# A change to a kernel

A Trainium2 kernel in Tile for eight cores. Each change is traced through the code before it is run; then its result is given, and at the end why.

## The inputs

From the reference program:

~~~python
D_MODEL = 1024
BATCH = 1
SEQ = 256
DEPTH = 2
N_META = 16
Q_BLOCK = 128
N_BRANCH = 4
BRANCH_WIDTH = 512
A_HEADS = 4
A_HEAD_DIM = 64
A_V_DIM = 2 * A_HEAD_DIM
B_HEADS = 4
B_KEY_DIM = 64
B_VAL_DIM = 128
B_GATE_RANK = 16
B_GATE_TAU = 16.0
B_CHUNK = 64
C_HEADS = 4
C_Q_RANK = 256
C_KV_RANK = 128
C_NOPE_DIM = 128
C_ROPE_DIM = 64
C_V_DIM = 128
ROPE_THETA = 10000.0
D_Q_HEADS = 8
D_KV_HEADS = 2
D_HEAD_DIM = 64
WINDOW = 128
N_BUCKETS = 32
MAX_DISTANCE = 128
N_BIAS_COLS = 2 * A_HEADS + D_Q_HEADS
D_FF = 2816
CONV_WIDTH = 3
NORM_EPS = 1e-6
NEG_INF = -1e30
IN_WIDTHS = (
    A_HEADS * 2 * A_HEAD_DIM,
    A_HEADS * 2 * A_HEAD_DIM,
    A_HEADS * A_V_DIM,
    B_HEADS * B_KEY_DIM,
    B_HEADS * B_KEY_DIM,
    B_HEADS * B_VAL_DIM,
    B_HEADS * B_VAL_DIM,
    2 * B_GATE_RANK,
    C_Q_RANK,
    C_KV_RANK,
    C_ROPE_DIM,
    D_Q_HEADS * D_HEAD_DIM,
    D_KV_HEADS * D_HEAD_DIM,
    D_KV_HEADS * D_HEAD_DIM,
    N_BRANCH * D_MODEL,
)
~~~

The reference program's inputs, by name, type and shape, before any split over the cores:

~~~text
x: bfloat16 [1, 256, 1024]
meta_tokens: bfloat16 [16, 1024]
rel_bias_table: bfloat16 [32, 16]
norm_mix_pre: bfloat16 [2, 1024]
norm_mix_post: bfloat16 [2, 1024]
norm_ffn_pre: bfloat16 [2, 1024]
norm_ffn_post: bfloat16 [2, 1024]
w_in: bfloat16 [2, 1024, 8416]
diff_lambda: bfloat16 [2, 4, 64]
diff_subln: bfloat16 [2, 128]
gla_gate_up: bfloat16 [2, 2, 16, 256]
gla_gate_bias: bfloat16 [2, 2, 256]
gla_norm: bfloat16 [2, 128]
mla_q_norm: bfloat16 [2, 256]
mla_w_q_up: bfloat16 [2, 256, 768]
mla_kv_norm: bfloat16 [2, 128]
mla_w_kv_up: bfloat16 [2, 128, 1024]
swa_sinks: bfloat16 [2, 8]
w_branch: bfloat16 [2, 4, 512, 1024]
w_out: bfloat16 [2, 1024, 1024]
ffn_w_up: bfloat16 [2, 1024, 5632]
ffn_conv_w: bfloat16 [2, 3, 5632]
ffn_conv_b: bfloat16 [2, 5632]
ffn_w_down: bfloat16 [2, 2816, 1024]
~~~

## The kernel

This version passes the check below. Parts that the changes do not touch are left out, as marked.

~~~python
import math
import ml_dtypes
import numpy as np
from concourse import mybir
import concourse.bass as bass
A = mybir.ActivationFunctionType
O = mybir.AluOpType
AX = mybir.AxisListType
BF = mybir.dt.bfloat16
F32 = mybir.dt.float32
ALL = [list(range(8))]
T = 272
EPS = 1e-6
NEG = -1e30
LNEXP = "natural_log_exp_and_others"
SYNC = mybir.DependencyInfo(mybir.DependencyClass.Sync, mybir.DependencyReason.DATA)
GELU = "gelu_apprx_tanh_and_others"
KCH = [(0, 128), (128, 128), (256, 16)]
FCH = [(0, 128), (128, 128), (256, 96)]
def input_shard_spec():
    return {}
def _bucket(rel):
    half, max_exact = 16, 8
    ret = np.where(rel > 0, half, 0)
    n = np.abs(rel)
    nf = np.maximum(n, 1).astype(np.float32)
    large = max_exact + (
        np.log(nf / np.float32(max_exact)) / np.float32(math.log(128 / max_exact)) * np.float32(half - max_exact)
    ).astype(np.int32)
    large = np.minimum(large, half - 1)
    return ret + np.where(n < max_exact, n, large)
def _onehots():
    out = np.zeros((33, 544), np.float32)
    for j in range(543):
        rel = j - 271
        out[int(_bucket(np.array(rel))), j] = 1.0
        if abs(rel) > 128:
            out[32, j] = 1.0
    return out
def _rope_table():
    inv = 10000.0 ** (-np.arange(32, dtype=np.float32) / 32)
    ang = np.arange(T, dtype=np.float32)[None, :] * inv[:, None]
    c, s = np.cos(ang), np.sin(ang)
    return np.concatenate([c, c, c, c, -s, s, -s, s], 0).astype(np.float32).reshape(2, 128, T)
def _const_mats():
    ident = np.eye(128, dtype=np.float32)
    anti = ident[::-1]
    return np.concatenate([ident, anti], 1).astype(ml_dtypes.bfloat16)
R_NORM = {"norm_mix_pre": 0, "norm_mix_post": 16, "norm_ffn_pre": 32, "norm_ffn_post": 48}
R_SUB, R_GLA, R_QN, R_KVN = 64, 66, 68, 72
SHARE = {
    "part_rx": "oAD", "la": "qpf", "absx": "qsf", "rt": "hrsA", "sg": "cv10", "ke": "cv11",
    "hrsB": "oA0", "hsqB": "hsqA", "dqt": "aqt", "dkt": "akt", "bqs": "knh", "bks": "knl",
    "kx": "qnh", "glt": "qnl",
    "tg0": "cv00", "tg1": "cv01", "tg2": "cv20", "tg3": "cv21", "PD0": "PA0", "PD1": "PA1", "PC0": "qx",
    "TD00": "TA0", "TD01": "TA1", "TD02": "TA2", "att0": "TC0", "att1": "TC1", "att2": "TC2",
}
def cw_row(l, j):
    return l * 3 + j if j < 3 else 6 + l
def kernel(tc, ins, outs):
    nc = tc.nc
    V, S, G, PE = nc.vector, nc.scalar, nc.gpsimd, nc.tensor
    pid = nc.partition_id()
    with (
        tc.sbuf_pool(name="const", bufs=1) as kp,
        tc.sbuf_pool(name="wts", bufs=1) as wp,
        tc.sbuf_pool(name="act", bufs=1) as ap_,
        tc.psum_pool(name="ps", bufs=1) as pp,
    ):
        _Kernel(tc, ins, outs, nc, V, S, G, PE, pid, kp, wp, ap_, pp).run()
class _Kernel:
    def __init__(self, tc, ins, outs, nc, V, S, G, PE, pid, kp, wp, sp, pp):
        self.__dict__.update(locals())
        self.t1 = pid < 4
    def mm(self, shape=(128, T), dt=F32):
        return self.pp.tile(list(shape), dt, name="mm", tag="mm", bufs=4)
    def w2(self):
        return self.pp.tile([128, 2, 512], F32, name="w2", tag="w2", bufs=2)
    def st(self, name, shape, dt=BF):
        return self.sp.tile(list(shape), dt, name=name, tag=SHARE.get(name, name))
    def open_window(self, t):
        if t is None:
            self.gate_inst = None
            return
        self.gate_inst = self.G.tensor_copy(self.junk[:], t).ins.name
    def ld_after(self, out, in_, **kw):
        d = self.ld(out, in_, **kw)
        if self.gate_inst is not None:
            self.tc.add_manual_dep(d.ins, self.gate_inst, SYNC)
        return d
    def table(self, name):
        self.tc.keep_in_program_order(self.S.preload_act_table_set(name))
    def ld(self, out, in_, eng=None, **kw):
        return (eng or self.nc.sync).dma_start(out=out, in_=in_, **kw)
    def warm(self, p, n):
        for _ in range(n):
            self.PE.matmul(p, lhsT=self.ones[:, 0:128], rhs=self.ones[:], start=True, stop=True)
    def group(self, lhs, rhs, m=128, n=8, out=None, warm=0):
        p = self.mm((m, T)) if out is None else out
        self.warm(p[:], warm)
        for c in range(n):
            self.PE.matmul(p[:], lhsT=lhs(c), rhs=rhs(c), start=(c == 0), stop=(c == n - 1))
        return p
    def constants(self):
        nc, kp = self.nc, self.kp
        V, G, PE, S = self.V, self.G, self.PE, self.S
        ins, pid = self.ins, self.pid
        act = nc.scalar
        rows = kp.tile([128, 128], BF, name="rows")
        V.memset(rows[:], 0.0)
        mats = kp.tile([128, 256], BF, name="mats")
        self.ld(mats[:], nc.inline_tensor(_const_mats(), name="cmats")[:, :], eng=act)
        chunks = lambda t: t[:, :].rearrange("l (c p) -> (l c) p", p=128)
        self.ld(rows[0:16, :], chunks(ins["norm_mix_pre"]), eng=act)
        hrow = kp.tile([34, 1024], BF, name="hrow")
        first = pid < 1
        row = nc.s_assert_within(
            (pid + first) * 34 - 16, 18, 222, skip_runtime_bounds_check_because="pid + first lies in 1..7"
        )
        self.ld(hrow[:], ins["x"][0, bass.ds(row, 34), :], cond=pid >= 1)
        self.ld(hrow[0:16, :], ins["meta_tokens"][:, :], cond=first)
        self.ld(hrow[16:34, :], ins["x"][0, 0:18, :], cond=first)
        self.ident = mats[:, 0:128]
        self.anti = mats[:, 128:256]
        self.ones = kp.tile([128, T], BF, name="ones")
        V.memset(self.ones[:], 1.0)
        self.eps = kp.tile([128, 1], F32, name="eps")
        V.memset(self.eps[:], EPS)
        pt = self.mm((128, 128), BF)
        PE.transpose(pt[:, 0:16], rows[0:16, :], self.ident[0:16, 0:16])
        self.vec = kp.tile([128, 128], F32, name="vec")
        V.tensor_copy(self.vec[:, 0:16], pt[:, 0:16])
        ph = self.mm((128, 8, 34), BF)
        for c in range(8):
            PE.transpose(ph[:, c, :], hrow[:, 128 * c : 128 * c + 128], self.ident[0:34, 0:34])
        self.h = kp.tile([128, 8, 34], F32, name="h")
        V.tensor_copy(self.h[:], ph[:])
    def early_loads(self):
        nc, kp, ins, pid = self.nc, self.kp, self.ins, self.pid
        g, act = nc.gpsimd, nc.scalar
        self.oh = kp.tile([33, 544], BF, name="oh")
        self.ld(self.oh[:], nc.inline_tensor(_onehots().astype(ml_dtypes.bfloat16), name="onehots")[:, :], eng=g)
        self.raw = kp.tile([32, 16], BF, name="tabraw")
        self.ld(self.raw[:], ins["rel_bias_table"][:, :], eng=g)
        rows = self.rows2 = kp.tile([64, 128], BF, name="rows2")
        self.V.memset(rows[:], 0.0)
        chunks = lambda t: t[:, :].rearrange("l (c p) -> (l c) p", p=128)
        self.ld(rows[R_QN - 16 : R_QN - 12, :], chunks(ins["mla_q_norm"]), eng=g)
        self.ld(rows[R_KVN - 16 : R_KVN - 14, :], ins["mla_kv_norm"][:, :], eng=g)
        for n, r in R_NORM.items():
            if r:
                self.ld(rows[r - 16 : r, :], chunks(ins[n]), eng=g)
        self.ld(rows[R_SUB - 16 : R_SUB - 14, :], ins["diff_subln"][:, :], eng=g)
        self.ld(rows[R_GLA - 16 : R_GLA - 14, :], ins["gla_norm"][:, :], eng=g)
        self.skall = kp.tile([128, 2, 16], BF, name="skall")
        self.V.memset(self.skall[:, :, 0:8], NEG)
        for l in range(2):
            self.ld(self.skall[:, l, 8:16], ins["swa_sinks"][l : l + 1, :].broadcast_to([128, 8]), eng=g)
        self.rt = rt = nc.inline_tensor(_rope_table(), name="ropetab")
        self.rope_own = kp.tile([64, 2, 34], F32, name="rope_own")
        self.ld(self.rope_own[:], rt[:, 0:64, bass.ds(pid * 34, 34)].rearrange("s p t -> p s t"))
        self.rowg = kp.tile([2, 2, 64], BF, name="rowg")
        self.ld(self.rowg[:], ins["gla_gate_bias"][:, :, bass.ds((pid % 4) * 64, 64)])
    def bias_tables(self):
        nc, kp = self.nc, self.kp
        V, G, PE, S = self.V, self.G, self.PE, self.S
        ins, pid = self.ins, self.pid
        oh, raw, skall = self.oh, self.raw, self.skall
        pr = self.mm((128, 64), BF)
        PE.transpose(pr[:], self.rows2[:], self.ident[0:64, 0:64])
        V.tensor_copy(self.vec[:, 16:80], pr[:])
        pt = self.mm((128, 2), BF)
        PE.transpose(pt[:], self.rowg[:].rearrange("l d n -> l (d n)"), self.ident[0:2, 0:2])
        self.gb = kp.tile([128, 2], F32, name="gb")
        V.tensor_copy(self.gb[:], pt[:])
        tab = kp.tile([33, 8, 2, 2], BF, name="tab")
        V.memset(tab[:], 0.0)
        V.memset(tab[32:33, 4:8, :, 1], NEG)
        for o in range(2):
            V.tensor_copy(tab[0:32, 0:4, :, o], raw[:, 0:8].rearrange("b (m h) -> b h m", m=2))
            V.tensor_copy(tab[0:32, 4:8, :, o], raw[:, 8:16].rearrange("b (h m) -> b h m", m=2))
        mine = kp.tile([33, 4], BF, name="tabmine")
        V.tensor_copy(mine[:], tab[:].rearrange("b c s o -> b (c s o)")[:, bass.ds(pid * 4, 4)])
        tv = kp.tile([4, 544], BF, name="tv")
        for s in range(2):
            p = self.mm((4, 272))
            PE.matmul(p[:], lhsT=mine[:], rhs=oh[:, 272 * s : 272 * s + 272], start=True, stop=True)
            V.tensor_copy(tv[:, 272 * s : 272 * s + 272], p[:])
        scr = nc.dram_tensor("biasvals", [4, 544], BF)
        self.ld(scr[:, :], tv[:])
        sk = kp.tile([128, 2, 2], BF, name="skb")
        V.tensor_copy(sk[:], skall[:, :, bass.ds(pid * 2, 2)])
        self.nsink = kp.tile([128, 2, 2], F32, name="nsink")
        V.tensor_scalar(self.nsink[:], sk[:], -1.0, None, O.mult)
        self.sink = kp.tile([128, 2, 2], F32, name="sink")
        V.tensor_copy(self.sink[:], sk[:])
        self.Bs = bs = kp.tile([128, 2, 3, T], BF, name="bs")
        def toep(out, row, off, dims):
            b = scr[row, off : off + 1]
            self.ld(out, bass.AP(b.tensor, b.offset, dims))
        for st in range(2):
            toep(bs[:, st, 0:2, 16:T], 2 * st + 1, 32, [[1, 128], [128, 2], [1, 256]])
            toep(bs[:, st, 0:2, 0:16], 2 * st, 16, [[1, 128], [128, 2], [1, 16]])
        toep(bs[0:16, :, 2, 16:T], 1, 16, [[1, 16], [1088, 2], [1, 256]])
        toep(bs[0:16, :, 2, 0:16], 0, 0, [[1, 16], [1088, 2], [1, 16]])
    def late_constants(self):
        nc, kp = self.nc, self.kp
        V, G, PE, S = self.V, self.G, self.PE, self.S
        ins, pid = self.ins, self.pid
        self.rope = kp.tile([128, 2, T], F32, name="rope")
        self.ld_after(self.rope[:], self.rt[:, :, :].rearrange("s p t -> p s t"))
        self.rowsb = rows = kp.tile([8, 2, 352], BF, name="rowsb")
        cw, cb = ins["ffn_conv_w"], ins["ffn_conv_b"]
        o = pid * 352
        self.ld_after(
            rows[0:6], cw[:, :, :].rearrange("l j (g n) -> (l j) g n", g=2)[:, :, bass.ds(o, 352)],
        )
        self.ld_after(rows[6:8], cb[:, :].rearrange("l (g n) -> l g n", g=2)[:, :, bass.ds(o, 352)])
        self.mf = kp.tile([128, T], BF, name="mf")
        self.mb = kp.tile([128, 384], BF, name="mb")
        for t, w, b, cm in ((self.mf, T, 0, -1), (self.mb, 384, 256, 1)):
            G.memset(t[:], 1.0)
            G.affine_select(
                out=t[:], in_=t[:], pattern=[[-cm, w]], compare_op=O.is_ge, fill=0.0, base=b, channel_multiplier=cm
            )
        lamb = kp.tile([128, 2, 2, 2, 64], BF, name="lamb")
        self.ld(
            lamb[:].rearrange("p l a b d -> p (l a b d)"),
            ins["diff_lambda"][:, :, :].rearrange("l f d -> (l f d)").unsqueeze(0).broadcast_to([128, 512]),
        )
        pr = kp.tile([128, 2, 2, 64], F32, name="lampr")
        V.tensor_tensor(pr[:], lamb[:, :, :, 0, :], lamb[:, :, :, 1, :], O.mult)
        ls = kp.tile([128, 2, 2], F32, name="lams")
        V.tensor_reduce(ls[:], pr[:], AX.X, O.add)
        S.activation(ls[:], ls[:], A.Exp)
        self.nlam = kp.tile([128, 2], F32, name="nlam")
        V.tensor_tensor(self.nlam[:], ls[:, :, 1], ls[:, :, 0], O.subtract)
        self.gsub = kp.tile([128, 2], F32, name="gsub")
        for l in range(2):
            li = 0.8 - 0.6 * math.exp(-0.3 * l)
            V.tensor_scalar(self.nlam[:, l : l + 1], self.nlam[:, l : l + 1], -li, None, O.add)
            V.tensor_scalar(self.gsub[:, l : l + 1], self.vec[:, R_SUB + l : R_SUB + l + 1], 1.0 - li, None, O.mult)
    def conv_constants(self):
        nc, kp = self.nc, self.kp
        V, G, PE, S = self.V, self.G, self.PE, self.S
        ins, pid = self.ins, self.pid
        rows = self.rowsb
        pt = self.mm((128, 8, 8), BF)
        for gv in range(2):
            for i, (f0, n) in enumerate(FCH):
                PE.transpose(pt[0:n, gv * 3 + i, :], rows[:, gv, f0 : f0 + n], self.ident[0:8, 0:8])
        self.vecb = kp.tile([128, 8, 8], F32, name="vecb")
        for i in range(3):
            n = FCH[i][1]
            V.tensor_copy(self.vecb[0:n, i : i + 4 : 3, :], pt[0:n, i : i + 4 : 3, :])
    def weights_attn(self, l):
        wp, ins, pid, ld = self.wp, self.ins, self.pid, self.ld_after
        w = ins["w_in"]
        c1, c2 = self.t1, pid >= 4
        h = pid % 4
        W = {}
        def cols(o, n):
            return w[l, :, bass.ds(o, n)].rearrange("(c p) n -> p c n", p=128)
        def t(name, n):
            return wp.tile([128, 8, n], BF, name="%s%d" % (name, l))
        W["qk0"] = t("w_qk0", 256)
        W["v"] = t("w_v", 192)
        W["lat"] = t("w_lat", 512)
        W["bd"] = t("w_bd", 288)
        a, b, v = W["qk0"], W["bd"], W["v"]
        ld(W["lat"][:, :, 0:448], cols(3104, 448), eng=self.nc.scalar if l == 0 else None)
        ld(a[:, :, 0:128], cols(h * 128, 128), cond=c1)
        ld(a[:, :, 0:128], cols(h * 128 + 3552, 128), cond=c2)
        ld(a[:, :, 128:256], cols(h * 128 + 512, 128), cond=c1)
        ld(a[:, :, 128:256], cols(h * 128 + 2560, 128), cond=c2)
        self.swap(W["lat"], 384, 448)
        return W
    def swap(self, t, a, b):
        self.G.tensor_copy(t[:, :, b : b + 32], t[:, :, a + 32 : a + 64])
        self.G.tensor_copy(t[:, :, b + 32 : b + 64], t[:, :, a : a + 32])
    def weights_attn2(self, l, W):
        wp, ins, pid, ld = self.wp, self.ins, self.pid, self.ld_after
        w = ins["w_in"]
        c2, c1 = pid >= 4, self.t1
        h = pid % 4
        b, v = W["bd"], W["v"]
        def cols(o, n):
            return w[l, :, bass.ds(o, n)].rearrange("(c p) n -> p c n", p=128)
        for o in (128, 192):
            ld(b[:, :, o : o + 64], cols((pid % 4) // 2 * 64 + 4064, 64), cond=c2)
        ld(v[:, :, 0:128], cols(h * 128 + 1024, 128), cond=c1)
        ld(v[:, :, 0:128], cols(h * 128 + 2048, 128), cond=c2)
        ld(v[:, :, 128:192], cols((pid % 4) // 2 * 64 + 4192, 64), cond=c2)
        last = ld(b[:, :, 256:288], cols(3072, 32), cond=c2).ins
        ld(b[:, :, 0:64], cols(h * 64 + 1536, 64), cond=c2)
        ld(b[:, :, 64:128], cols(h * 64 + 1792, 64), cond=c2)
        W["qu"] = wp.tile([128, 2, 384], BF, name="w_qu%d" % l)
        ld(
            W["qu"][:, :, 0:192],
            ins["mla_w_q_up"][l, :, bass.ds(h * 192, 192)].rearrange("(c p) n -> p c n", p=128),
        )
        W["kvu"] = wp.tile([128, 256], BF, name="w_kvu", tag="w_kvu")
        ld(W["kvu"][:], ins["mla_w_kv_up"][l, :, bass.ds(h * 256, 256)])
        W["gu"] = wp.tile([32, 128], BF, name="w_gu", tag="w_gu")
        self.G.memset(W["gu"][:], 0.0)
        for d in range(2):
            ld(W["gu"][16 * d : 16 * d + 16, 64 * d : 64 * d + 64], ins["gla_gate_up"][l, d, :, bass.ds(h * 64, 64)])
        return last
    def prep_qu(self, W):
        self.swap(W["qu"], 128, 256)
        self.swap(W["qu"], 128, 320)
        self.G.tensor_copy(W["qu"][:, :, 192:256], W["qu"][:, :, 128:192])
    def weights_gate(self, l, W, ns):
        if "gate" not in W:
            W["gate"] = self.wp.tile([128, 8, 4, 128], BF, name="w_gate", tag="w_gate")
        for n in ns:
            self.ld_after(
                W["gate"][:, :, n, :],
                self.ins["w_in"][l, :, bass.ds(self.pid * 128 + 4320 + 1024 * n, 128)].rearrange(
                    "(c p) n -> p c n", p=128
                ),
            )
    def weights_merge(self, l, W):
        wp, ins, pid, ld = self.wp, self.ins, self.pid, self.ld_after
        W["br"] = wp.tile([128, 16, 128], BF, name="w_br", tag="w_br")
        ld(W["br"][:], ins["w_branch"][l, :, :, bass.ds(pid * 128, 128)].rearrange("n (h p) d -> p (n h) d", p=128))
    def weights_rest(self, l, W):
        wp, ins, pid, ld = self.wp, self.ins, self.pid, self.ld_after
        W["out"] = wp.tile([128, 8, 1024], BF, name="w_out", tag="w_out")
        for i in range(2):
            ld(
                W["out"][:, 4 * i : 4 * i + 4, :],
                ins["w_out"][l, 512 * i : 512 * i + 512, :].rearrange("(c p) n -> p c n", p=128),
            )
    def weights_ffn(self, l, W):
        wp, ins, pid, ld = self.wp, self.ins, self.pid, self.ld_after
        W["up"] = wp.tile([128, 8, 2, 352], BF, name="w_up", tag="w_up")
        for gv in range(2):
            ld(
                W["up"][:, :, gv, :],
                ins["ffn_w_up"][l, :, bass.ds(pid * 352 + 2816 * gv, 352)].rearrange("(c p) n -> p c n", p=128),
            )
        W["dn"] = wp.tile([128, 3, 1024], BF, name="w_dn", tag="w_dn")
        ld(W["dn"][:, 0:2, :], ins["ffn_w_down"][l, bass.ds(pid * 352, 256), :].rearrange("(c p) n -> p c n", p=128))
        ld(W["dn"][0:96, 2, :], ins["ffn_w_down"][l, bass.ds(pid * 352 + 256, 96), :])
    def allgather(self, name, src, f):
        o = self.st(name, [128, 8, f])
        with self.tc.collective(replica_groups=ALL, shared_outs=[o[:]], sems=1) as cc:
            (r,) = cc.sems
            inc = cc.remote_dma_broadcast_einops(o[:], src, remote_sem=r, repeat="R p f -> S p R f")
            cc.wait_inc(r, inc, acquire=[o[:]])
        return o
    def alltoall(self, name, src, f):
        o = self.st(name, [128, 8, f])
        with self.tc.collective(replica_groups=ALL, shared_outs=[o[:]], sems=1) as cc:
            (r,) = cc.sems
            inc = cc.remote_dma_broadcast_einops(o[:], src, remote_sem=r, rearrange="R p S f -> S p R f")
            cc.wait_inc(r, inc, acquire=[o[:]])
        return o
    def rstd(self, name, ss, n, width, rows=128):
        r = self.st(name, [128, width], F32)
        self.S.activation(r[0:rows], ss, A.Ln, bias=self.eps[0:rows], scale=1.0 / n)
        self.S.activation(r[0:rows], r[0:rows], A.Exp, scale=-0.5)
        return r
    def token_rstd(self, name, src):
# ... lines 366 to 371 left out
    def gain(self, name, l):
        r = R_NORM[name] + 8 * l
        return self.vec[:, r : r + 8].unsqueeze(2).broadcast_to([128, 8, 34])
    def prenorm_gather(self, gname, l):
        V = self.V
        hg = self.st("hg", [128, 8, 34], F32)
        V.tensor_tensor(hg[:], self.h[:], self.gain(gname, l), O.mult)
        r = self.token_rstd("rs_pre", self.h[:])
        return self.emit_u(hg, r, True)
    def emit_u(self, hg, r, split):
        V = self.V
        rb = r[:].unsqueeze(1).broadcast_to([128, 8, 34])
        u = self.st("u_own", [128, 2, 8, 34])
        V.tensor_tensor(u[:, 0], hg[:], rb, O.mult)
        if split:
            V.tensor_tensor(hg[:], hg[:], rb, O.mult)
            self.u_last = V.tensor_tensor(u[:, 1], hg[:], u[:, 0], O.subtract).ins
            self.u_own = u
        return self.allgather("u_all", u[:, 0].rearrange("p c t -> p (c t)"), T)
    def sums(self, dst, sq, start, stop):
        for c in range(8):
            self.PE.matmul(
                dst, lhsT=self.ones[:, 0:128], rhs=sq[:, c, :], start=(start and c == 0), stop=(stop and c == 7)
            )
    def before_residual(self, gname, l):
        self.hg0 = self.st("hg0", [128, 8, 34], F32)
        self.V.tensor_tensor(self.hg0[:], self.h[:], self.gain(gname, l), O.mult)
        self.hsq = self.st("hsq", [128, 8, 34])
        self.S.activation(self.hsq[:], self.h[:], A.Square)
    def residual(self, f, scale, gname, l, next_g, next_l, split=False):
        V, S = self.V, self.S
        sq = self.st("tok_sq", [128, 8, 34])
        S.activation(sq[:], f[:], A.Square, scale=scale)
        s3 = self.mm((128, 2, 34))
        if next_g:
            self.sums(s3[:, 1], self.hsq, True, False)
        self.sums(s3[:, 0], sq, next_g is None, True)
        r = self.rstd("rs_post", s3[:, 0], 1024, 34)
        rb = r[:].unsqueeze(1).broadcast_to([128, 8, 34])
        fg = self.st("fg", [128, 8, 34], F32)
        V.scalar_tensor_tensor(fg[:], f[:], scale, self.gain(gname, l), O.mult, O.mult)
        u = None
        if next_g:
            fh = self.st("fh", [128, 8, 34])
            V.tensor_tensor(fh[:], fg[:], self.h[:], O.mult)
            fsq = self.st("fsq", [128, 8, 34])
            S.activation(fsq[:], fg[:], A.Square)
            s4 = self.mm((128, 2, 34))
            self.sums(s4[:, 0], fh, True, False)
            self.sums(s4[:, 1], fsq, False, True)
            hg = self.st("hg", [128, 8, 34], F32)
            V.tensor_tensor(hg[:], fg[:], self.gain(next_g, next_l), O.mult)
            t = self.st("s_next", [128, 34], F32)
            V.tensor_tensor(t[:], r[:], s4[:, 1], O.mult)
            V.scalar_tensor_tensor(t[:], s4[:, 0], 2.0, t[:], O.mult, O.add)
            V.tensor_tensor(t[:], t[:], r[:], O.mult)
            V.tensor_tensor(t[:], t[:], s3[:, 1], O.add)
            r2 = self.rstd("rs_pre", t[:], 1024, 34)
            V.tensor_tensor(hg[:], hg[:], rb, O.mult)
            V.tensor_tensor(hg[:], hg[:], self.hg0[:], O.add)
            u = self.emit_u(hg, r2, split)
        V.tensor_tensor(fg[:], fg[:], rb, O.mult)
        V.tensor_tensor(self.h[:], self.h[:], fg[:], O.add)
        return u
    def latents(self, l, W):
        V, S, PE = self.V, self.S, self.PE
        L = self.mm((128, 4, 2, 34))
        for i in range(4):
            for c in range(8):
                PE.matmul(
                    L[:, i], lhsT=W["lat"][:, c, 128 * i : 128 * i + 128], rhs=self.u_own[:, :, c, :],
                    start=(i == 0 and c == 0), stop=(i == 3 and c == 7),
                )
        lf = self.st("lat_f", [128, 4, 34], F32)
        S.activation(lf[:], L[:, :, 0, :], A.Copy)
        V.tensor_tensor(lf[:], lf[:], L[:, :, 1, :], O.add)
        sq = self.st("lat_sq", [128, 3, 34])
        S.activation(sq[:], lf[:, 0:3, :], A.Square)
        ss = self.mm((128, 2, 34))
        for j, i in enumerate((0, 1)):
            PE.matmul(ss[:, 0], lhsT=self.ones[:, 0:128], rhs=sq[:, i], start=(j == 0), stop=False)
        PE.matmul(ss[:, 1], lhsT=self.ones[:, 0:128], rhs=sq[:, 2], start=False, stop=True)
        r = self.st("lat_r", [128, 2, 34], F32)
        for i, n in enumerate((256, 128)):
            S.activation(r[:, i], ss[:, i], A.Ln, bias=self.eps[:], scale=1.0 / n)
        S.activation(r[:], r[:], A.Exp, scale=-0.5)
        out = self.st("lat_out", [128, 7, 34])
        kt = self.st("lat_kt", [64, 2, 34], F32)
        V.tensor_tensor(kt[:, 0], lf[0:64, 3], self.rope_own[:, 0], O.mult)
        sw = self.st("lat_sw", [64, 34], F32)
        V.tensor_copy(sw[:], lf[64:128, 3])
        V.tensor_tensor(kt[:, 1], sw[:], self.rope_own[:, 1], O.mult)
        V.tensor_tensor(kt[:, 0], kt[:, 0], kt[:, 1], O.add)
        V.tensor_copy(out[0:64, 3], kt[:, 0])
        V.tensor_tensor(out[64:128, 3], kt[:, 0], out[0:64, 3], O.subtract)
        gv = [R_QN + 2 * l, R_QN + 2 * l + 1, R_KVN + l]
        for i in range(3):
            V.scalar_tensor_tensor(
                lf[:, i], lf[:, i], self.vec[:, gv[i] : gv[i] + 1], r[:, i // 2], O.mult, O.mult
            )
        V.tensor_copy(out[:, 0:3], lf[:, 0:3])
        self.lat_last = V.tensor_tensor(out[:, 4:7], lf[:, 0:3], out[:, 0:3], O.subtract).ins
        o = self.allgather("lat_all", out[:].rearrange("p s t -> p (s t)"), 238)
        self.lat = o[:].rearrange("p r (s t) -> p s r t", t=34)
    def softmax(self, tag, streams, l, scale=1.0, fill=None):
        V, S, PE = self.V, self.S, self.PE
        ws = [(self.w2(), self.mm((16, T))) for _ in streams]
        dst = lambda si, i: ws[si][0][:, i, 0:T] if i < 2 else ws[si][1][:]
        nt = len(streams[0]["q"])
        for i, (q0, n) in enumerate(KCH):
# ... lines 482 to 496 left out
        for si, s in enumerate(streams):
# ... lines 498 to 503 left out
            V.tensor_reduce(m[0:16, 2:3], s2[:], AX.X, O.max, negate=True)
            if scale != 1.0:
                V.tensor_scalar(m[:], m[:], scale, None, O.mult)
            if s.get("sink"):
                b = s["bias"]
                V.tensor_scalar(m[:], m[:], self.nsink[:, l, b : b + 1], None, O.min)
            P = self.st("P%s%d" % (tag, si), [128, 3, T])
            for i, (q0, n) in enumerate(KCH):
                S.activation(
                    P[0:n, i, :], dst(si, i), A.Exp, bias=m[0:n, i : i + 1], scale=scale, accum_out=z[0:n, i : i + 1]
                )
            if s.get("sink"):
                e = self.st("es%s%d" % (tag, si), [128, 3], F32)
                S.activation(e[:], m[:], A.Exp, bias=self.sink[:, l, b : b + 1])
                V.tensor_tensor(z[:], z[:], e[:], O.add)
            V.reciprocal(z[:], z[:])
            res.append((P, z))
        return res
    def transposed(self, tag, P):
        out = []
        for c, (k0, n) in enumerate(KCH):
            pt = self.mm((n, T), BF)
            for i, (q0, nq) in enumerate(KCH):
                self.PE.transpose(pt[:, q0 : q0 + nq], P[0:nq, i, k0 : k0 + n], self.ident[0:nq, 0:nq])
            t = self.st("T%s%d" % (tag, c), [n, T])
            if c == 1:
                self.V.tensor_copy(t[:], pt[:])
            else:
                self.S.activation(t[:], pt[:], A.Copy)
            out.append(t)
        return out
    def head_norm(self, tag, o, g, width=T):
        sq = self.st("hsq" + tag, [128, T])
        self.S.activation(sq[:], o, A.Square)
        ss = self.mm()
        self.PE.matmul(ss[:], lhsT=self.ones[:, 0:128], rhs=sq[:], start=True, stop=True)
        return self.rstd("hrs" + tag, ss[:], 128, T)
    def values_a(self, W, uc, av):
        PE, S = self.PE, self.S
# ... lines 543 to 549 left out
    def attn_a(self, l, W, u, uc, o0):
        V, S, PE = self.V, self.S, self.PE
        us = lambda c: u[:, :, c, :]
        qk = W["qk0"]
        aq = self.group(lambda c: qk[:, c, 0:128], us)
        aqt = self.st("aqt", [128, T])
        S.activation(aqt[:], aq[:], A.Copy, scale=0.125)
        ak = self.group(lambda c: qk[:, c, 128:256], us)
        akt = self.st("akt", [128, T])
        V.tensor_copy(akt[:], ak[:])
        av = []
        (P0, r0), (P1, r1) = self.softmax(
            "A", [{"q": [aqt[64 * m : 64 * m + 64]], "k": [akt[64 * m : 64 * m + 64]], "bias": m} for m in range(2)], l,
            fill=lambda: self.values_a(W, uc, av),
        )
        V.tensor_scalar(r1[:], r1[:], self.nlam[:, l : l + 1], None, O.mult)
        for i, (q0, n) in enumerate(KCH):
            V.tensor_scalar(P0[0:n, i, :], P0[0:n, i, :], r0[0:n, i : i + 1], None, O.mult)
            V.scalar_tensor_tensor(P0[0:n, i, :], P1[0:n, i, :], r1[0:n, i : i + 1], P0[0:n, i, :], O.mult, O.add)
        pt = self.transposed("A", P0)
        o = self.mm()
        for c, (k0, n) in enumerate(KCH):
            PE.matmul(o[:], lhsT=av[c][:], rhs=pt[c][:], start=(c == 0), stop=(c == 2))
        oa = self.st("oA0", [128, T], F32)
        V.tensor_scalar(oa[:], o[:], self.gsub[:, l : l + 1], None, O.mult)
        r = self.head_norm("A", o[:], None)
        V.tensor_tensor(o0[:], oa[:], r[:], O.mult)
    def attn_c(self, l, W, o1):
        V, S, PE = self.V, self.S, self.PE
        lt = self.lat
        ks = [(0, 0), (1, 1), (0, 4), (1, 5)]
        def qup(o):
            return self.group(lambda i: W["qu"][:, ks[i][0], o : o + 128], lambda i: lt[:, ks[i][1]], n=4)
        def pair(name, p, rows=128):
            hi, lo = self.st(name + "h", [128, T]), self.st(name + "l", [rows, T])
            S.activation(hi[:], p, A.Copy)
            V.tensor_tensor(lo[:], p[0:rows], hi[0:rows], O.subtract)
            return hi, lo
        qp = qup(128)
        qpf = self.st("qpf", [128, T], F32)
        V.tensor_tensor(qpf[:], qp[:], self.rope[:, 0], O.mult)
        qs = qup(256)
        qsf = self.st("qsf", [128, T], F32)
        V.tensor_tensor(qsf[:], qs[:], self.rope[:, 1], O.mult)
        V.tensor_tensor(qpf[:], qpf[:], qsf[:], O.add)
        kn = self.group(lambda i: W["kvu"][:, 0:128], lambda i: lt[:, 2 + 4 * i], n=2)
        knh, knl = pair("kn", kn[:])
        qn = qup(0)
        qnh, qnl = pair("qn", qn[:])
        qph, qpl = pair("qp", qpf[:], 64)
        klc = self.st("klc", [128, T])
        V.tensor_copy(klc[:].rearrange("p (r t) -> p r t", t=34), lt[:, 2])
        kpc = self.st("kpc", [128, T])
        V.tensor_copy(kpc[:].rearrange("p (r t) -> p r t", t=34), lt[:, 3])
        cv = []
        for c, (k0, n) in enumerate(KCH):
            p = self.mm((n, 128))
            PE.matmul(p[:], lhsT=klc[:, k0 : k0 + n], rhs=W["kvu"][:, 128:256], start=True, stop=True)
            t = self.st("cv%d" % c, [n, 128])
            S.activation(t[:], p[:], A.Copy)
            cv.append(t)
        ((P, r),) = self.softmax(
            "C",
            [{
                "q": [qnh[:], qnl[:], qnh[:], qph[:], qpl[:]],
                "k": [knh[:], knh[:], knl[:], kpc[:], kpc[0:64]],
            }],
            l, scale=192.0 ** -0.5,
        )
        for i, (q0, n) in enumerate(KCH):
            V.tensor_scalar(P[0:n, i, :], P[0:n, i, :], r[0:n, i : i + 1], None, O.mult)
        pt = self.transposed("C", P)
        o = self.mm()
        for c, (k0, n) in enumerate(KCH):
            PE.matmul(o[:], lhsT=cv[c][:], rhs=pt[c][:], start=(c == 0), stop=(c == 2))
        V.tensor_copy(o1[:], o[:])
    def attn_d(self, l, W, u, uc, o0):
        V, S, PE = self.V, self.S, self.PE
        us = lambda c: u[:, :, c, :]
# ... lines 629 to 631 left out
        S.activation(dqt[:], dq[:], A.Copy, scale=0.125)
        dk = self.group(lambda c: bd[:, c, 128:256], us)
        dkt = self.st("dkt", [128, T])
        V.tensor_copy(dkt[:], dk[:])
        bv, dv, la, ab = [], [], self.st("la", [128, T], F32), self.st("absx", [128, T], F32)
        def fill():
            gl = self.group(lambda c: bd[:, c, 256:288], us, m=32)
            glt = self.st("glt", [32, T])
            V.tensor_copy(glt[:], gl[:])
            for c, (k0, n) in enumerate(KCH):
# ... lines 642 to 644 left out
                t = self.st("bv%d" % c, [n, 128])
                S.activation(t[:], p[:, 0:128], A.Copy)
                bv.append(t)
                t = self.st("dv%d" % c, [n, 64])
                V.tensor_copy(t[:], p[:, 128:192])
                dv.append(t)
            pre = self.mm()
            PE.matmul(pre[:], lhsT=W["gu"][:], rhs=glt[:], start=True, stop=True)
            gb = self.gb[:, l : l + 1]
            S.activation(ab[:], pre[:], A.Abs, bias=gb)
            V.tensor_scalar(la[:], pre[:], gb, 0.0, O.add, O.min)
            S.activation(ab[:], ab[:], A.Exp, scale=-1.0)
            S.activation(ab[:], ab[:], A.Ln, bias=1.0)
        PD = self.softmax(
# ... lines 659 to 666 left out
        for m, (P, r) in enumerate(PD):
            for i, (q0, n) in enumerate(KCH):
                V.tensor_scalar(P[0:n, i, :], P[0:n, i, :], r[0:n, i : i + 1], None, O.mult)
            tps.append(self.transposed("D%d" % m, P))
        od = self.mm()
        for c, (k0, n) in enumerate(KCH):
# ... lines 673 to 676 left out
        Bx = self.st("Bx", [128, T], F32)
        V.tensor_tensor_scan(Bx[:], self.onesf[:], la[:], 0.0, O.mult, O.add)
        V.tensor_tensor(Bx[64:128], la[64:128], Bx[64:128], O.subtract)
        return bv, Bx
    def attn_b(self, l, W, u, bv, Bx, o1):
        V, S, PE = self.V, self.S, self.PE
        us = lambda c: u[:, :, c, :]
        bqk = self.group(lambda c: W["bd"][:, c, 0:128], us)
        bq = self.st("bqs", [128, T])
        bk = self.st("bks", [128, T])
        for d in range(2):
            S.activation(bk[64 * d : 64 * d + 64, :], bqk[64:128, :], A.Copy)
        br = self.group(lambda c: W["qk0"][:, c, 128:256], us)
        ref = self.st("gref", [128, 3], F32)
        for i, (k0, n) in enumerate(KCH):
            V.tensor_copy(ref[0:64, i : i + 1], Bx[0:64, k0 + n // 2 - 1 : k0 + n // 2])
            V.tensor_copy(ref[64:128, i : i + 1], Bx[64:128, k0 + n // 2 : k0 + n // 2 + 1])
        ke = self.st("ke", [128, T], F32)
        kx = self.st("kx", [128, T])
        for i, (k0, n) in enumerate(KCH):
            V.tensor_scalar(ke[:, k0 : k0 + n], Bx[:, k0 : k0 + n], ref[:, i : i + 1], -1280.0, O.subtract, O.max)
        S.activation(kx[:], ke[:], A.Exp, scale=-1.0 / 16)
        qe = self.st("qe", [128, 3, T], F32)
        qx = self.st("qx", [128, 3, T])
        for i in range(3):
            V.tensor_scalar(qe[:, i, :], Bx[:], ref[:, i : i + 1], 1280.0, O.subtract, O.min)
            S.activation(qx[:, i, :], qe[:, i, :], A.Exp, scale=1.0 / 16)
        for d in range(2):
            V.tensor_scalar(bq[64 * d : 64 * d + 64, :], bqk[0:64, :], 0.125, None, O.mult)
        V.tensor_tensor(kx[:], kx[:], bk[:], O.mult)
        for i in range(3):
            V.tensor_tensor(qx[:, i, :], qx[:, i, :], bq[:], O.mult)
        ob = self.mm()
        for i, (k0, n) in enumerate(KCH):
            e = k0 + n
            sc = self.mm((n, T))
            sb = self.mm((n, T))
            PE.matmul(sc[:, k0:T], lhsT=kx[0:64, k0:e], rhs=qx[0:64, i, k0:T], start=True, stop=True)
            PE.matmul(sb[:, 0:e], lhsT=kx[64:128, k0:e], rhs=qx[64:128, i, 0:e], start=True, stop=True)
            att = self.st("att%d" % i, [n, T])
            atb = self.st("atb%d" % i, [n, T])
            V.tensor_tensor(att[:, k0:T], sc[:, k0:T], self.mf[0:n, 0 : T - k0], O.mult)
            V.tensor_tensor(atb[:, 0:e], sb[:, 0:e], self.mb[0:n, 256 - k0 : 256 + n], O.mult)
            PE.matmul(ob[:, k0:T], lhsT=bv[i][:], rhs=att[:, k0:T], start=(i == 0), stop=False)
            PE.matmul(ob[:, 0:e], lhsT=bv[i][:], rhs=atb[:, 0:e], start=False, stop=(i == 2))
        rt = self.st("rt", [128, T], F32)
        sg = self.st("sg", [128, T], F32)
        V.tensor_scalar(sg[:], br[:], -1.0, 40.0, O.mult, O.min)
        V.tensor_copy(rt[:], br[:])
        S.activation(sg[:], sg[:], A.Exp)
        S.activation(sg[:], sg[:], A.Ln, bias=1.0)
        S.activation(sg[:], sg[:], A.Exp, scale=-1.0)
        V.scalar_tensor_tensor(rt[:], rt[:], self.vec[:, R_GLA + l : R_GLA + l + 1], sg[:], O.mult, O.mult)
        V.tensor_tensor(rt[:], rt[:], ob[:], O.mult)
        r = self.head_norm("B", ob[:], None)
        V.tensor_tensor(o1[:], rt[:], r[:], O.mult)
    def layer(self, l, W):
        V, S, PE, G = self.V, self.S, self.PE, self.G
        u_all = self.prenorm_gather("norm_mix_pre", 0) if l == 0 else self.u_next
        self.open_window(u_all[0:1, 0, 0:1])
        if l == 0:
            d = self.weights_attn2(0, W)
            with self.tc.issue_after(self.u_last), self.tc.issue_after(d):
                self.bias_tables()
        else:
            self.weights_gate(l, W, (0, 1))
        self.latents(l, W)
        if l == 0:
            with self.tc.issue_after(self.lat_last):
                self.late_constants()
        self.open_window(self.lat[0:1, 0, 0, 0:1])
        if l == 0:
            self.prep_qu(W)
            self.weights_gate(l, W, (0, 1))
        self.weights_gate(l, W, (2, 3))
        self.weights_merge(l, W)
        u = u_all[:].rearrange("p r (c t) -> p r c t", c=8)
        us = lambda c: u[:, :, c, :]
        uc = self.st("uc", [128, 8, T])
        V.tensor_copy(
            uc[:].rearrange("p c (r t) -> p r c t", t=34), u,
        ) if False else [
            V.tensor_copy(uc[:, c, :].rearrange("p (r t) -> p r t", t=34), u[:, :, c, :]) for c in range(8)
        ]
        o0 = self.st("o0", [128, T])
        o1 = self.st("o1", [128, T])
        with self.tc.If(self.t1) as cmp:
            self.attn_a(l, W, u, uc, o0)
        with cmp.Else():
            bv, Bx = self.attn_d(l, W, u, uc, o0)
        g0 = self.allgather("oAD", o0[:], T)
        self.open_window(g0[0:1, 0, 0:1])
        self.weights_rest(l, W)
        self.weights_ffn(l, W)
        if l == 0:
            self.conv_constants()
        with self.tc.If(self.t1) as cmp:
            self.attn_c(l, W, o1)
        with cmp.Else():
            self.attn_b(l, W, u, bv, Bx, o1)
        g1 = self.allgather("oCB", o1[:], T)
        self.before_residual("norm_ffn_pre", l)
        tg = []
        for n in range(4):
            p = self.group(lambda c: W["gate"][:, c, n, :], us)
            t = self.st("tg%d" % n, [128, T])
            S.activation(t[:], p[:], A.Tanh, scale=0.5)
            tg.append(t)
        acc = None
        mg = self.st("mg", [128, T])
        order = [(0, g0, 0), (3, g0, 4), (2, g1, 0), (1, g1, 4)]
        for i, (n, g, r0) in enumerate(order):
            y = self.group(lambda c: W["br"][:, 4 * n + c, :], lambda c: g[:, r0 + c, :], n=4)
            m = self.st("my%d" % i, [128, T], F32)
            V.scalar_tensor_tensor(m[:], tg[n][:], 1.0, y[:], O.add, O.mult)
            if acc is not None:
                dst = mg if i == 3 else acc
                V.tensor_tensor(dst[:], acc[:], m[:], O.add)
            else:
                acc = m
        self.table(LNEXP)
# ... lines 798 to 808 left out
        if l == 0:
            self.W1 = self.weights_attn(1)
            self.weights_attn2(1, self.W1)
            self.prep_qu(self.W1)
        self.table(GELU)
# ... lines 814 to 817 left out
        for i, (f0, n) in enumerate(FCH):
            cv = []
            for gv in range(2):
                p = self.group(lambda c: W["up"][:, c, gv, f0 : f0 + n], lambda c: uf[:, :, c, :], m=n, warm=12 if i + gv == 0 else 0)
                w = lambda j: self.vecb[0:n, gv * 3 + i, cw_row(l, j) : cw_row(l, j) + 1]
                t = self.st("cv%d%d" % (i, gv), [n, T], F32)
                S.activation(t[:], p[:], A.Identity, scale=w(1), bias=w(3))
                V.scalar_tensor_tensor(t[:, 1:T], p[:, 0 : T - 1], w(0), t[:, 1:T], O.mult, O.add)
                V.scalar_tensor_tensor(t[:, 0 : T - 1], p[:, 1:T], w(2), t[:, 0 : T - 1], O.mult, O.add)
                cv.append(t)
            S.activation(cv[0][:], cv[0][:], A.Gelu_apprx_tanh)
            f = self.st("ff%d" % i, [n, T])
            V.tensor_tensor(f[:], cv[0][:], cv[1][:], O.mult)
            fs.append((f, n))
        part = self.st("part", [128, 8, 8, 34])
        for c in range(8):
# ... lines 834 to 839 left out
            if c % 2:
                S.activation(part[:, :, c, :], src, A.Copy)
            else:
                V.tensor_copy(part[:, :, c, :], src)
        self.table(LNEXP)
# ... lines 845 to 848 left out
        for r in range(8):
            PE.matmul(ff, lhsT=self.ident, rhs=rc[:, r, :], start=(r == 0), stop=(r == 7))
        if l == 0:
            self.u_next = self.residual(f, 1.0, "norm_ffn_post", l, "norm_mix_pre", 1, split=True)
        else:
            self.residual(f, 1.0, "norm_ffn_post", l, None, None)
    def run(self):
        nc, V, S, PE = self.nc, self.V, self.S, self.PE
        self.onesf = self.kp.tile([128, T], F32, name="onesf")
        self.G.memset(self.onesf[:], 1.0)
        self.junk = self.kp.tile([1, 1], BF, name="junk")
        self.open_window(None)
        self.constants()
        W0 = self.weights_attn(0)
        self.table(LNEXP)
        self.early_loads()
        self.layer(0, W0)
        self.layer(1, self.W1)
        hb = self.st("hb", [128, 8, 34])
        V.tensor_copy(hb[:], self.h[:])
        pt = self.mm((34, 8, 128), BF)
        for c in range(8):
            PE.transpose(pt[:, c, :], hb[:, c, :], self.ident)
        own = self.st("fin_own", [34, 1024])
        V.tensor_copy(own[:], pt[:].rearrange("p c d -> p (c d)"))
        fin = self.st("fin", [34, 8, 1024])
        with self.tc.collective(replica_groups=ALL, shared_outs=[fin[:]], sems=1) as cc:
            (r,) = cc.sems
            inc = cc.remote_dma_broadcast_einops(fin[:], own[:], remote_sem=r, repeat="R p f -> S p R f")
            cc.wait_inc(r, inc, acquire=[fin[:]])
        out = self.outs[0]
        self.ld(out[0, 18:256, :].rearrange("(r p) d -> p r d", p=34), fin[:, 1:8, :])
        self.ld(out[0, 0:18, :], fin[16:34, 0, :], eng=nc.scalar)
~~~

## The check

Each version is built for the chip and then run in the instruction-level simulator with its race detector on. The run must end, and the outputs must be finite and agree with the reference within bounds. A version can fail by a data race, a semaphore race, a deadlock, NaN or inf, wrong values, a read of memory that it has not written, or a refusal by the build. The simulator fills memory that was never written with NaN and refuses most reads of bytes that still belong to an earlier tile. Tile gives a tile its slot at its first write; tiles of one tag take their slots in the order in which the code first writes them, while other ready work may be reordered; a deadlock over slots is found when the kernel is built.

## Change 1, to the kernel above

~~~diff
--- before.py
+++ after.py
@@ -1,4 +1,5 @@
 import math
+from contextlib import nullcontext
 import ml_dtypes
 import numpy as np
 from concourse import mybir
@@ -47,7 +48,7 @@
     anti = ident[::-1]
     return np.concatenate([ident, anti], 1).astype(ml_dtypes.bfloat16)
 R_NORM = {"norm_mix_pre": 0, "norm_mix_post": 16, "norm_ffn_pre": 32, "norm_ffn_post": 48}
-R_SUB, R_GLA, R_QN, R_KVN = 64, 66, 68, 72
+R_GLA, R_QN, R_KVN, R_SUB = 64, 66, 70, 72
 SHARE = {
     "part_rx": "oAD", "la": "qpf", "absx": "qsf", "rt": "hrsA", "sg": "cv10", "ke": "cv11",
     "hrsB": "oA0", "hsqB": "hsqA", "dqt": "aqt", "dkt": "akt", "bqs": "knh", "bks": "knl",
@@ -112,6 +113,10 @@
         self.ld(mats[:], nc.inline_tensor(_const_mats(), name="cmats")[:, :], eng=act)
         chunks = lambda t: t[:, :].rearrange("l (c p) -> (l c) p", p=128)
         self.ld(rows[0:16, :], chunks(ins["norm_mix_pre"]), eng=act)
+        self.raw = kp.tile([32, 16], BF, name="tabraw")
+        self.ld(self.raw[:], ins["rel_bias_table"][:, :], eng=act)
+        self.oh = kp.tile([33, 544], BF, name="oh")
+        self.ld(self.oh[:], nc.inline_tensor(_onehots().astype(ml_dtypes.bfloat16), name="onehots")[:, :], eng=act)
         hrow = kp.tile([34, 1024], BF, name="hrow")
         first = pid < 1
         row = nc.s_assert_within(
@@ -137,42 +142,25 @@
         V.tensor_copy(self.h[:], ph[:])
     def early_loads(self):
         nc, kp, ins, pid = self.nc, self.kp, self.ins, self.pid
-        g, act = nc.gpsimd, nc.scalar
-        self.oh = kp.tile([33, 544], BF, name="oh")
-        self.ld(self.oh[:], nc.inline_tensor(_onehots().astype(ml_dtypes.bfloat16), name="onehots")[:, :], eng=g)
-        self.raw = kp.tile([32, 16], BF, name="tabraw")
-        self.ld(self.raw[:], ins["rel_bias_table"][:, :], eng=g)
-        rows = self.rows2 = kp.tile([64, 128], BF, name="rows2")
-        self.V.memset(rows[:], 0.0)
         chunks = lambda t: t[:, :].rearrange("l (c p) -> (l c) p", p=128)
-        self.ld(rows[R_QN - 16 : R_QN - 12, :], chunks(ins["mla_q_norm"]), eng=g)
-        self.ld(rows[R_KVN - 16 : R_KVN - 14, :], ins["mla_kv_norm"][:, :], eng=g)
-        for n, r in R_NORM.items():
-            if r:
-                self.ld(rows[r - 16 : r, :], chunks(ins[n]), eng=g)
-        self.ld(rows[R_SUB - 16 : R_SUB - 14, :], ins["diff_subln"][:, :], eng=g)
-        self.ld(rows[R_GLA - 16 : R_GLA - 14, :], ins["gla_norm"][:, :], eng=g)
-        self.skall = kp.tile([128, 2, 16], BF, name="skall")
-        self.V.memset(self.skall[:, :, 0:8], NEG)
-        for l in range(2):
-            self.ld(self.skall[:, l, 8:16], ins["swa_sinks"][l : l + 1, :].broadcast_to([128, 8]), eng=g)
+        rows = self.rows2 = kp.tile([8, 128], BF, name="rows2")
+        self.ld(rows[0:4, :], chunks(ins["mla_q_norm"]))
+        self.ld(rows[4:6, :], ins["mla_kv_norm"][:, :])
+        self.ld(rows[6:8, :], ins["diff_subln"][:, :])
         self.rt = rt = nc.inline_tensor(_rope_table(), name="ropetab")
         self.rope_own = kp.tile([64, 2, 34], F32, name="rope_own")
         self.ld(self.rope_own[:], rt[:, 0:64, bass.ds(pid * 34, 34)].rearrange("s p t -> p s t"))
         self.rowg = kp.tile([2, 2, 64], BF, name="rowg")
         self.ld(self.rowg[:], ins["gla_gate_bias"][:, :, bass.ds((pid % 4) * 64, 64)])
-    def bias_tables(self):
+        self.skall = kp.tile([128, 2, 16], BF, name="skall")
+        self.V.memset(self.skall[:, :, 0:8], NEG)
+        for l in range(2):
+            self.ld(self.skall[:, l, 8:16], ins["swa_sinks"][l : l + 1, :].broadcast_to([128, 8]), eng=nc.gpsimd)
+    def bias_values(self):
         nc, kp = self.nc, self.kp
         V, G, PE, S = self.V, self.G, self.PE, self.S
         ins, pid = self.ins, self.pid
-        oh, raw, skall = self.oh, self.raw, self.skall
-        pr = self.mm((128, 64), BF)
-        PE.transpose(pr[:], self.rows2[:], self.ident[0:64, 0:64])
-        V.tensor_copy(self.vec[:, 16:80], pr[:])
-        pt = self.mm((128, 2), BF)
-        PE.transpose(pt[:], self.rowg[:].rearrange("l d n -> l (d n)"), self.ident[0:2, 0:2])
-        self.gb = kp.tile([128, 2], F32, name="gb")
-        V.tensor_copy(self.gb[:], pt[:])
+        oh, raw = self.oh, self.raw
         tab = kp.tile([33, 8, 2, 2], BF, name="tab")
         V.memset(tab[:], 0.0)
         V.memset(tab[32:33, 4:8, :, 1], NEG)
@@ -186,8 +174,20 @@
             p = self.mm((4, 272))
             PE.matmul(p[:], lhsT=mine[:], rhs=oh[:, 272 * s : 272 * s + 272], start=True, stop=True)
             V.tensor_copy(tv[:, 272 * s : 272 * s + 272], p[:])
-        scr = nc.dram_tensor("biasvals", [4, 544], BF)
+        self.scr = scr = nc.dram_tensor("biasvals", [4, 544], BF)
         self.ld(scr[:, :], tv[:])
+    def bias_tables(self):
+        nc, kp = self.nc, self.kp
+        V, G, PE, S = self.V, self.G, self.PE, self.S
+        ins, pid = self.ins, self.pid
+        scr, skall = self.scr, self.skall
+        pr = self.mm((128, 8), BF)
+        PE.transpose(pr[:], self.rows2[:], self.ident[0:8, 0:8])
+        V.tensor_copy(self.vec[:, R_QN : R_QN + 8], pr[:])
+        pt = self.mm((128, 2), BF)
+        PE.transpose(pt[:], self.rowg[:].rearrange("l d n -> l (d n)"), self.ident[0:2, 0:2])
+        self.gb = kp.tile([128, 2], F32, name="gb")
+        V.tensor_copy(self.gb[:], pt[:])
         sk = kp.tile([128, 2, 2], BF, name="skb")
         V.tensor_copy(sk[:], skall[:, :, bass.ds(pid * 2, 2)])
         self.nsink = kp.tile([128, 2, 2], F32, name="nsink")
@@ -216,6 +216,12 @@
             rows[0:6], cw[:, :, :].rearrange("l j (g n) -> (l j) g n", g=2)[:, :, bass.ds(o, 352)],
         )
         self.ld_after(rows[6:8], cb[:, :].rearrange("l (g n) -> l g n", g=2)[:, :, bass.ds(o, 352)])
+        rows3 = self.rows3 = kp.tile([64, 128], BF, name="rows3")
+        V.memset(rows3[:], 0.0)
+        for n, r in R_NORM.items():
+            if r:
+                self.ld_after(rows3[r - 16 : r, :], ins[n][:, :].rearrange("l (c p) -> (l c) p", p=128))
+        self.ld_after(rows3[48:50, :], ins["gla_norm"][:, :])
         self.mf = kp.tile([128, T], BF, name="mf")
         self.mb = kp.tile([128, 384], BF, name="mb")
         for t, w, b, cm in ((self.mf, T, 0, -1), (self.mb, 384, 256, 1)):
@@ -245,6 +251,9 @@
         V, G, PE, S = self.V, self.G, self.PE, self.S
         ins, pid = self.ins, self.pid
         rows = self.rowsb
+        pt = self.mm((128, 64), BF)
+        PE.transpose(pt[:], self.rows3[:], self.ident[0:64, 0:64])
+        V.tensor_copy(self.vec[:, 16:66], pt[:, 0:50])
         pt = self.mm((128, 8, 8), BF)
         for gv in range(2):
             for i, (f0, n) in enumerate(FCH):
@@ -382,7 +391,7 @@
         V = self.V
         rb = r[:].unsqueeze(1).broadcast_to([128, 8, 34])
         u = self.st("u_own", [128, 2, 8, 34])
-        V.tensor_tensor(u[:, 0], hg[:], rb, O.mult)
+        self.u_first = V.tensor_tensor(u[:, 0], hg[:], rb, O.mult).ins
         if split:
             V.tensor_tensor(hg[:], hg[:], rb, O.mult)
             self.u_last = V.tensor_tensor(u[:, 1], hg[:], u[:, 0], O.subtract).ins
@@ -430,8 +439,9 @@
             V.tensor_tensor(hg[:], hg[:], rb, O.mult)
             V.tensor_tensor(hg[:], hg[:], self.hg0[:], O.add)
             u = self.emit_u(hg, r2, split)
-        V.tensor_tensor(fg[:], fg[:], rb, O.mult)
-        V.tensor_tensor(self.h[:], self.h[:], fg[:], O.add)
+        with self.tc.issue_after(self.u_first) if next_g else nullcontext():
+            V.tensor_tensor(fg[:], fg[:], rb, O.mult)
+            V.tensor_tensor(self.h[:], self.h[:], fg[:], O.add)
         return u
     def latents(self, l, W):
         V, S, PE = self.V, self.S, self.PE
@@ -735,8 +745,8 @@
         u_all = self.prenorm_gather("norm_mix_pre", 0) if l == 0 else self.u_next
         self.open_window(u_all[0:1, 0, 0:1])
         if l == 0:
-            d = self.weights_attn2(0, W)
-            with self.tc.issue_after(self.u_last), self.tc.issue_after(d):
+            self.weights_attn2(0, W)
+            with self.tc.issue_after(self.u_last):
                 self.bias_tables()
         else:
             self.weights_gate(l, W, (0, 1))
@@ -750,6 +760,7 @@
             self.weights_gate(l, W, (0, 1))
         self.weights_gate(l, W, (2, 3))
         self.weights_merge(l, W)
+        self.weights_rest(l, W)
         u = u_all[:].rearrange("p r (c t) -> p r c t", c=8)
         us = lambda c: u[:, :, c, :]
         uc = self.st("uc", [128, 8, T])
@@ -760,27 +771,36 @@
         ]
         o0 = self.st("o0", [128, T])
         o1 = self.st("o1", [128, T])
+        gr = [self.st("gr%d" % n, [128, T], F32) for n in range(3)]
+        def gate(n):
+            p = self.group(lambda c: W["gate"][:, c, n, :], us)
+            G.tensor_copy(gr[n][:], p[:])
         with self.tc.If(self.t1) as cmp:
             self.attn_a(l, W, u, uc, o0)
+            gate(0)
         with cmp.Else():
             bv, Bx = self.attn_d(l, W, u, uc, o0)
+            gate(0)
         g0 = self.allgather("oAD", o0[:], T)
         self.open_window(g0[0:1, 0, 0:1])
-        self.weights_rest(l, W)
         self.weights_ffn(l, W)
         if l == 0:
             self.conv_constants()
         with self.tc.If(self.t1) as cmp:
             self.attn_c(l, W, o1)
+            gate(1)
+            gate(2)
         with cmp.Else():
             self.attn_b(l, W, u, bv, Bx, o1)
+            gate(1)
+            gate(2)
         g1 = self.allgather("oCB", o1[:], T)
         self.before_residual("norm_ffn_pre", l)
+        gr.append(self.group(lambda c: W["gate"][:, c, 3, :], us))
         tg = []
         for n in range(4):
-            p = self.group(lambda c: W["gate"][:, c, n, :], us)
             t = self.st("tg%d" % n, [128, T])
-            S.activation(t[:], p[:], A.Tanh, scale=0.5)
+            S.activation(t[:], gr[n][:], A.Tanh, scale=0.5)
             tg.append(t)
         acc = None
         mg = self.st("mg", [128, T])
@@ -861,6 +881,7 @@
         self.constants()
         W0 = self.weights_attn(0)
         self.table(LNEXP)
+        self.bias_values()
         self.early_loads()
         self.layer(0, W0)
         self.layer(1, self.W1)
~~~

### Trace

**Step 1. The diff in order.**
- Import of `nullcontext`.
- `R_GLA, R_QN, R_KVN, R_SUB = 64, 66, 70, 72`: columns of `vec`.
- `constants`: `raw` and `oh` are created and loaded here on the scalar queue.
- `early_loads`: `rows2` shrinks to [8, 128] with three loads on sync and no memset; `skall` moves to the end.
- `bias_values` split from `bias_tables`: `tab`, `mine`, `tv`, `self.scr`; two PSUM `mm` tiles.
- `bias_tables`: an 8-row transpose into `vec[:, R_QN : R_QN + 8]`.
- `late_constants`: new `rows3` [64, 128], memset, four gated loads.
- `conv_constants`: transpose of `rows3` into `vec[:, 16:66]`, one more `mm` tile.
- `emit_u`, `residual`: `u_first`, and an `issue_after` around the last two Vector operations.
- `layer`: the `issue_after(d)` goes; `weights_rest` moves earlier; new tags `gr0` to `gr2`; `gate(n)` runs inside the branches; gate 3 stays in PSUM for its Tanh.
- `run`: `bias_values` before `early_loads`.

**Step 2. Do the new `vec` columns match their readers?** `rows2[0:4]` is the query norm, two layers of 256 values in chunks of 128, four rows. `rows2[4:6]` is the kv norm and `rows2[6:8]` is `diff_subln`. The destination starts at `R_QN` = 66, so query rows land at 66 to 69, kv at 70 and 71, and subln at 72 and 73. `latents` reads `R_QN + 2 * l` = 66, 67 for layer 0 and 68, 69 for layer 1, then `R_KVN + l` = 70, 71. `late_constants` reads `R_SUB + l` = 72, 73. All agree. All eight rows are loaded, 4 + 2 + 2, so the removed memset leaves no unwritten row under `PE.transpose(pr[:], self.rows2[:], self.ident[0:8, 0:8])`.

**Step 3. `rows3` and columns 16 to 65.** The norms with r = 16, 32, 48 fill rows 0 to 15, 16 to 31 and 32 to 47. `rows3[48:50]` takes `gla_norm`. The memset covers rows 50 to 63. The transpose has out [128, 64], input [64, 128], identity 64 by 64, and the copy takes columns 0 to 49 into `vec` 16 to 65, so gla sits at 64 and 65 = `R_GLA`. First readers: `attn_b` reads `R_GLA + l`, and `before_residual` reads `norm_ffn_pre` at 32. Both stand after `self.conv_constants()` in layer 0. In the first gather, `norm_mix_pre` at 0 to 15 comes from `constants`. Written before read in program order, and the tile dependencies supply the waits.

**Step 4. `bias_values` moved ahead.** It reads `self.raw` and `self.oh`, both loaded in `constants`, which `run` calls first. `mine` is [33, 4], `oh` is [33, 272] per half, out [4, 272]; 272 fp32 is 1088 bytes, inside one bank. `tab` is memset wholly, then its rows 0 to 31 are copied. `self.scr` is set before `bias_tables` reads it. The store into `scr` and the `toep` loads go through a DRAM tensor as before, with store first in the code. The names `oh` and `raw` have no other reader in the printed lines.

**Step 5. `early_loads`, `u_first`, `residual`.** `skall` columns 0 to 7 are memset and 8 to 15 loaded for both layers, before `V.tensor_copy(sk[:], ...)`. `emit_u` always sets `self.u_first` when `next_g` is set, because `residual` calls it in that case. The edge goes from an earlier Vector instruction to two later Vector instructions of the same program order, so no cycle arises. With `next_g` None the `nullcontext()` is used. `hg0` reads `h` before the update by program order.

**Step 6. `weights_rest` earlier.** `W["out"]` has tag `w_out` with one slot. In layer 1 its load follows layer 0's last reader of `w_out` in the code, whose lines are partly left out (in `layer`), so it waits for that release; the release does not depend on layer 1. It is gated by the copy of `lat`, already issued when the window was opened. No circular wait appears in the printed lines.

**Step 7. The gate block.** In `layer`:
`p = self.group(lambda c: W["gate"][:, c, n, :], us)`
`G.tensor_copy(gr[n][:], p[:])`.
Which memory holds `p`? `group` with `out=None` makes `p = self.mm((m, T))`, and `mm` returns `self.pp.tile(...)`, where `pp` is `tc.psum_pool(name="ps", bufs=1)`. So `p` is a PSUM tile of [128, 272] fp32. Which engine is `G`? `V, S, PE, G = self.V, self.S, self.PE, self.G`, and `kernel` sets `V, S, G, PE = nc.vector, nc.scalar, nc.gpsimd, nc.tensor`. So `G` is GpSimd, named explicitly, and not an engine chosen by the scheduler.

The first trip is `gate(0)` in the `If` branch of layer 0; the others are `gate(0)` in `Else`, and `gate(1)` and `gate(2)` in both branches, again in layer 1: twelve such instructions in the program, each with a PSUM source. The Trainium skill's page on PSUM states that GpSimd has no PSUM read or write port and that any GpSimd operation with a PSUM operand fails the compiler back end's verifier with "GPSIMD Instructions cannot access PSUM".

Does any other GpSimd use in the kernel show PSUM reads being accepted? The printed compute ones are `open_window` (reads gathered SBUF tiles), `swap` and `prep_qu` (weights in SBUF), memsets and `affine_select` on SBUF. None has a PSUM operand. Automatic routing away from GpSimd concerns engine-agnostic operations only, and this call names its engine. The suspicion leads to a failure at build.

**Step 8. Remaining places, briefly.** `gr` tiles 0 to 2 are [128, 272] fp32, 1088 bytes each, 3264 bytes per partition together; `rows3` adds 256 bytes, and `rows2` keeps its 256 bytes per partition, since its width is unchanged. The total cannot be formed, because left-out lines also allocate tiles. `gr[3]` is a PSUM tile read by `S.activation`, which is legal for the scalar engine; with `mm` having four slots, the later `y` groups wait for its Tanh, which depends on nothing later. Both branches write `gr[n]`, so each core has its values before the Tanh reads. Had the copy been legal, values would be the same as before, fp32 through a copy.

**Step 9. Weighing.** Steps 2 to 6 closed on the column arithmetic and on the order of writers and readers. The one fault is in step 7: an explicit GpSimd copy out of PSUM, present on every schedule and met while the program is built, before any simulated instruction. The expected outcome is a refusal by the build over an operand the engine may not touch.

Verdict before the run: the build refuses it (chance of passing: 3 in 100).

### Result

The version was refused by the build.

~~~text
ValueError: I-520 (InstTensorCopy): ins[0], tensor 'mm_511', is in PSUM, which the Pool engine (nc.gpsimd) cannot read or write, and the compiler refuses it. Issue this instruction on nc.vector or nc.scalar, or give it a tensor in SBUF
~~~

## Trying a fix

Step 7 found it. Tensor 'mm_511' is an `mm` tile that `group` returns, and I-520 reads it as `p[:]` in `G.tensor_copy(gr[n][:], p[:])`. The one line serves all three gates in both arms; it needs an engine that reads PSUM.

~~~diff
--- before.py
+++ after.py
@@ -775,5 +775,5 @@
         def gate(n):
             p = self.group(lambda c: W["gate"][:, c, n, :], us)
-            G.tensor_copy(gr[n][:], p[:])
+            V.tensor_copy(gr[n][:], p[:])
         with self.tc.If(self.t1) as cmp:
             self.attn_a(l, W, u, uc, o0)
~~~

VectorE reads PSUM and writes SBUF, and the fp32 values reach the Tanh unchanged. Each `mm` slot is released after its copy, so no new circular wait arises. The gates keep their early places. The refusal may have hidden a space fault: `gr0` to `gr2` add 3264 bytes per partition and `rows3` adds 256, against a total that left-out lines keep unknown. That is the main risk, and success remains more likely. Chance of passing: 73 in 100.

The patched version passed the check.

The run confirms that a VectorE copy lets the build accept the version, and that the space total, the forecast's main risk, fits; the patched version was not run on a chip. The patch cures the fault and adds no order beyond the copy's own. It gives up one part of the change, the placing of these copies on GpSimd, and puts them in VectorE's queue. The printed lines show no other such copy to mend.

## Why change 1 failed

The deciding rule is in the message, which bars the Pool engine from reading or writing PSUM, and in the Trainium skill's page on PSUM, which gives GpSimd no access to it. VectorE and ScalarE may read PSUM, and both may write SBUF.

The kernel before the change had no such copy: its Tanh on `S` read the PSUM tile `p` directly.

On a chip. The build refuses this version, so no program exists and nothing reaches a chip.

The trace in hindsight. Step 7 decided it, and its count of twelve holds: six `gate` calls per layer over two layers.

Step 8 is false in "the later `y` groups wait for its Tanh": the `mm` tag has `bufs=4` and `gr[3]` holds one slot, so only a group given that slot waits on the Tanh for its slot.

The vec columns, the moved loads, the earlier `weights_rest` and the `issue_after` edges of steps 2 to 6 were not simulated in the failing version, but the patched version keeps them and passes, which settles those doubts for the check, as well as the space total left open in step 8. Step 6 rested partly on left-out lines of `layer`.

To carry over. When a change adds a copy of a matmul result, follow its source to the pool that made it and its engine variable to the engine it is bound to: an explicit `nc.gpsimd` operation may not take a PSUM operand.
